# A change to a kernel

A Trainium2 kernel in Tile. Each change is traced through the code before it is run; then its result is given, and at the end why.

## The inputs

From the reference program:

~~~python
D_MODEL = 1024
BATCH = 1
SEQ = 1024
DEPTH = 1
SSD_D_INNER = 1024
SSD_HEAD_DIM = 64
SSD_HEADS = SSD_D_INNER // SSD_HEAD_DIM
SSD_GROUPS = 2
SSD_D_STATE = 128
SSD_CONV = 4
SSD_CHUNK = 128
SSD_CONV_DIM = SSD_D_INNER + 2 * SSD_GROUPS * SSD_D_STATE
SSD_NORM_EPS = 1e-5
DA_HEADS = 8
DA_HEAD_DIM = 64
DA_WIDTH = DA_HEADS * 2 * DA_HEAD_DIM
ROPE_THETA = 500000.0
ROPE_DIM = DA_HEAD_DIM // 4
Q_BLOCK = 128
SUBLN_EPS = 1e-5
D_FF = 2816
FFN_CONV = 3
N_BRANCH = 2
NORM_EPS = 1e-6
IN_SPLITS = (
    SSD_D_INNER,
    SSD_D_INNER + SSD_CONV_DIM,
    SSD_D_INNER + SSD_CONV_DIM + SSD_HEADS,
    SSD_D_INNER + SSD_CONV_DIM + SSD_HEADS + DA_WIDTH,
    SSD_D_INNER + SSD_CONV_DIM + SSD_HEADS + 2 * DA_WIDTH,
    SSD_D_INNER + SSD_CONV_DIM + SSD_HEADS + 3 * DA_WIDTH,
)
IN_WIDTH = SSD_D_INNER + SSD_CONV_DIM + SSD_HEADS + 3 * DA_WIDTH + N_BRANCH * D_MODEL
kernel_name = 'hybrid_ssd_diffattn_gated_convffn'
~~~

The reference program's inputs, by name, type and shape:

~~~text
x: float32 [1, 1024, 1024]
c: float32 [1, 1024]
w_ada: float32 [1, 1024, 6144]
b_ada: float32 [1, 6144]
pre_norm1_w: float32 [1, 1024]
w_in: float32 [1, 1024, 7696]
conv_ssd_w: float32 [1, 4, 1536]
conv_ssd_b: float32 [1, 1536]
dt_bias: float32 [1, 16]
a_log: float32 [1, 16]
d_skip: float32 [1, 16]
ssd_norm_w: float32 [1, 1024]
w_ssd_o: float32 [1, 1024, 1024]
lambda_q1: float32 [1, 64]
lambda_k1: float32 [1, 64]
lambda_q2: float32 [1, 64]
lambda_k2: float32 [1, 64]
subln_w: float32 [1, 128]
w_attn_o: float32 [1, 1024, 1024]
w_out: float32 [1, 1024, 1024]
post_norm1_w: float32 [1, 1024]
pre_norm2_w: float32 [1, 1024]
w_up: float32 [1, 1024, 5632]
conv_ffn_w: float32 [1, 3, 5632]
conv_ffn_b: float32 [1, 5632]
w_down: float32 [1, 2816, 1024]
post_norm2_w: float32 [1, 1024]
~~~

## The kernel

This version passes the check below. Parts that the changes do not touch are left out, as marked.

~~~python
import math
from collections import deque
from contextlib import ExitStack
import numpy as np
import concourse.bass as bass
import concourse.tile as tile
from concourse import mybir
from concourse._compat import with_exitstack
F32 = mybir.dt.float32
F32R = mybir.dt.float32r
AF = mybir.ActivationFunctionType
ALU = mybir.AluOpType
AX = mybir.AxisListType
P = 128
D = 1024
S = 1024
HALF = 512
KD = D // P
NH = 16
NFF = 22
# ... lines 21 to 32 left out
        self.of = {}
    def get(self, name, dtype=F32, shape=(P, D)):
        k = self.free_list.pop(0)
        t = self.pool.tile(list(shape), dtype, tag=f"s{k}", name=name, bufs=1)
        self.of[id(t)] = (k, t)
        return t
# ... lines 39 to 44 left out
    def put(self, *tiles):
        for t in tiles:
            k, _ = self.of.pop(id(t))
            self.free_list.append(k)
@with_exitstack
def kernel_body(ctx: ExitStack, tc: tile.TileContext, a: dict, out: bass.AP, dbg=None):
    nc = tc.nc
    V, A, G, T, SP = nc.vector, nc.scalar, nc.gpsimd, nc.tensor, nc.sync
    cp = ctx.enter_context(tc.tile_pool(name="cp", bufs=1))
    wp = ctx.enter_context(tc.tile_pool(name="wp", bufs=1))
    sp = ctx.enter_context(tc.tile_pool(name="sp", bufs=1))
    pp = ctx.enter_context(tc.tile_pool(name="pp", bufs=1, space=bass.MemoryType.PSUM))
    dp = ctx.enter_context(tc.tile_pool(name="dp", bufs=1, space=bass.MemoryType.DRAM))
    SL = Slots(sp, NSLOT)
    def const(name, shape, dtype=F32):
        return cp.tile(shape, dtype, tag=name, name=name)
    pairs_of_banks = ExitStack()
    pmm = pairs_of_banks.enter_context(tc.tile_pool(name="pmm", bufs=1, space=bass.MemoryType.PSUM))
    def ps_mm(name):
        return pmm.tile([P, 2, HALF], F32, tag="mm", name=name, bufs=2)
    def ps_wa(name):
        return pp.tile([P, HALF], F32, tag="wa", name=name, bufs=2)
    def ps_wb(name):
        return pp.tile([P, HALF], F32, tag="wb", name=name, bufs=1)
    def ps_wc(name):
        return pp.tile([P, HALF], F32, tag="wc", name=name, bufs=1)
    def split(hi, lo, raw):
        A.activation(hi, raw, AF.Copy)
        V.tensor_tensor(lo, raw, hi.bitcast(F32), op=ALU.subtract)
    def load_block(ap, name):
        raw = wp.tile([P, KD, P], F32, tag="wraw", name=f"{name}_raw", bufs=3)
        SP.dma_start(raw.rearrange("p k c -> p (k c)"), ap)
        hi = wp.tile([P, KD, P], F32R, tag="whi", name=f"{name}_hi", bufs=4)
        lo = wp.tile([P, KD, P], F32R, tag="wlo", name=f"{name}_lo", bufs=4)
# ... lines 79 to 81 left out
        raw = wp.tile([P, nk, w], F32, tag="wraw", name=f"{name}_raw", bufs=3)
        SP.dma_start(raw, src[k0 * P : (k0 + nk) * P, c0 : c0 + w].rearrange("(k p) c -> p k c", p=P))
        hi = wp.tile([P, nk, w], F32R, tag="whi", name=f"{name}_hi", bufs=4)
        lo = wp.tile([P, nk, w], F32R, tag="wlo", name=f"{name}_lo", bufs=4)
# ... lines 86 to 93 left out
    def block_half(ps, w, x, half):
        mm3(ps, [((w[0][:, k, :], w[1][:, k, :]), (x[k][half][:, 0, :], x[k][half][:, 1, :])) for k in range(KD)])
    def new_hl(name):
        return SL.get(name, F32R, (P, 2, HALF))
    def dump(name, ap):
        if dbg is not None and name in dbg:
# ... lines 100 to 111 left out
        V.tensor_scalar(dst, ss, mean_scale, eps, op0=ALU.mult, op1=ALU.add)
# ... lines 113 to 115 left out
    hT = [[new_hl(f"hT{k}_{h}") for h in range(2)] for k in range(KD)]
# ... lines 117 to 126 left out
    KH = KD // 2
# ... lines 128 to 135 left out
        A.activation(junk, xts[i], AF.Square, accum_out=ss1[:, i : i + 1])
    def square_v(i):
        V.scalar_tensor_tensor(prod, xts[i], 1.0, xts[i], op0=ALU.mult, op1=ALU.mult, accum_out=ss1[:, i : i + 1])
# ... lines 139 to 159 left out
        ps = next_bank(f"xtr{k}_{half}")
# ... lines 161 to 165 left out
        hi, lo = hT[k][half][:, 0, :], hT[k][half][:, 1, :]
        A.activation(hi, ps, AF.Identity, scale=a1[:, k : k + 1], bias=sh1[:, k : k + 1])
        A.activation(xh, ps, AF.Identity, scale=a1[:, k : k + 1], bias=sh1[:, k : k + 1])
        return lambda: V.tensor_tensor(lo, xh, hi.bitcast(F32), op=ALU.subtract)
    firsts = (("w_xbc", 0), ("w_xbc", 1), ("w_gate", 0))
    raw0 = [wp.tile([P, KD, P], F32, tag="wraw", name=f"wf{b}_raw", bufs=3) for b in range(3)]
    w0 = [[wp.tile([P, KD, P], F32R, tag=f"w{n}", name=f"wf{b}_{n}", bufs=4) for n in ("hi", "lo")] for b in range(3)]
# ... lines 173 to 190 left out
    with tc.manual_schedule(engines={EN.PE, EN.DVE, EN.Activation, EN.SP}):
# ... lines 192 to 249 left out
        last = (0, 1)
        for n, u in enumerate(units):
# ... lines 252 to 267 left out
            elif 3 < n < 7:
                first_low(n - 4, 4, 8)
            products(*last)
            last = u
        products(*last)
        SL.put(junk, *adat, srow, prod, *xts)
    order = (("b11", "X"), ("b21", "Z"), ("t2", "X"), ("t1", "Y"), ("t3", "X"), ("b22", "Y"), ("t4", "X"))
    pairs = [("gs", 4, 5), ("gs", 6, 7), ("qk", 2, 2)] + [("xbc", b, b + 1) for b in range(2, 12, 2)]
    HX = {"b11": [hT[k][0] for k in range(KH)], "b21": [hT[k + KH][0] for k in range(KH)], "b22": [hT[k + KH][1] for k in range(KH)]}
    b12 = [hT[k][1] for k in range(KH)]
    qscale = {"w_q": 0.125, "w_k": 1.0}
# ... lines 279 to 287 left out
    zd = [dp.tile([P, D], F32, tag=f"zd{i}", name=f"zd{i}") for i in range(8)]
    vd = [dp.tile([P, D], F32, tag=f"vd{i}", name=f"vd{i}") for i in range(8)]
    yd = [dp.tile([P, D], F32, tag=f"yd{i}", name=f"yd{i}") for i in range(8)]
    gsd = [dp.tile([P, S], F32, tag=f"gsd{j}", name=f"gsd{j}") for j in range(8)]
    gad = [dp.tile([P, S], F32, tag=f"gad{j}", name=f"gad{j}") for j in range(8)]
    msd = [dp.tile([P, S], F32, tag=f"msd{j}", name=f"msd{j}") for j in range(8)]
    atd = [dp.tile([P, S], F32, tag=f"atd{j}", name=f"atd{j}") for j in range(8)]
    x1d = [dp.tile([P, D], F32, tag=f"x1d{i}", name=f"x1d{i}") for i in range(8)]
    KF = NFF // 2
    gld = {n: dp.tile([P, KF, HALF], F32, tag=f"gld_{n}", name=f"gld_{n}") for n in ("a11", "a12", "a22")}
    gld |= {n: dp.tile([P, KF, 2, HALF], F32, tag=f"gld_{n}", name=f"gld_{n}") for n in ("s12", "s34")}
    wtd = {n: dp.tile([P, KF, 2, HALF], F32, tag=f"wtd_{n}", name=f"wtd_{n}") for n in ("12", "34")}
    qd = [dp.tile([P, S], F32, tag=f"qd{m}", name=f"qd{m}") for m in range(NH)]
    khd = [dp.tile([64, S], F32, tag=f"khd{m}", name=f"khd{m}") for m in range(NH)]
    kld = [dp.tile([64, S], F32, tag=f"kld{m}", name=f"kld{m}") for m in range(NH)]
# ... lines 303 to 308 stand in the diff
        if b < 2:
            pieces = [(8 * b + m, 0, 16 * m, 16) for m in range(8)]
        else:
            r = 0
            while r < P:
                m, d0 = divmod((b - 2) * P + r, 48)
                n = min(48 - d0, P - r)
                pieces.append((m, 16 + d0, r, n))
                r += n
        for m, d0, r, n in pieces:
            if kind == "w_q":
                SP.dma_start(qd[m][d0 : d0 + n, :], hi[r : r + n, :])
                SP.dma_start(qd[m][64 + d0 : 64 + d0 + n, :], lo[r : r + n, :])
            else:
                SP.dma_start(khd[m][d0 : d0 + n, :], hi[r : r + n, :])
                SP.dma_start(kld[m][d0 : d0 + n, :], lo[r : r + n, :])
    def gate_out(ps, half, dst):
        e = vev[:, half, :]
        A.activation(e, ps, AF.Tanh, scale=0.5)
        SP.dma_start(dst[:, half * HALF : (half + 1) * HALF], e)
    thirds = ((0, 346), (346, 346), (692, 348))
    z_raw, wz = [], []
    def fetch_z(c0, wdt, kp):
        raw = zraw[:, :, :wdt] if kp == 3 else wp.tile([P, 2, wdt], F32, tag="wraw", name=f"wz{c0}_{kp}_raw", bufs=3)
        SP.dma_start(raw, a["w_zdt"][2 * kp * P : (2 * kp + 2) * P, c0 : c0 + wdt].rearrange("(k p) c -> p k c", p=P))
        return raw
    def split_z(c0, wdt, kp, raw):
        hi = wp.tile([P, 2, wdt], F32R, tag="whi", name=f"wz{c0}_{kp}_hi", bufs=4)
        lo = wp.tile([P, 2, wdt], F32R, tag="wlo", name=f"wz{c0}_{kp}_lo", bufs=4)
        split(hi, lo, raw)
        return hi, lo
    xw, xhl, xbank = {}, {}, {}
    x_loads = [(n, m) for m in range(len(pairs)) for n in "fv"]
    def x_load():
        if not x_loads:
# ... lines 344 to 350 stand in the diff
        n = order[p][0]
        if n in ("b11", "b21"):
            return xw["f", m][:, p]
        if n == "t4":
            return xw["v", m][:, 1]
        i, j = {"t2": (0, 0), "t1": (0, 1), "t3": (1, 0), "b22": (1, 1)}[n]
        return sab[i][:, j]
    def x_split(m, p):
        i = 7 * m + p
        t = xhl[m, p] = wp.tile([P, 2, KH, P], F32R, tag=("whi", "wlo")[i % 2], name=f"xw{m}_{order[p][0]}", bufs=4)
        A.activation(t[:, 0], x_left(m, p), AF.Copy)
        V.tensor_tensor(t[:, 1], x_left(m, p), t[:, 0].bitcast(F32), op=ALU.subtract)
    def x_sum(m, i):
        if m >= len(pairs):
            return
        (a11, a12), (a21, a22) = [[xw[n, m][:, h] for h in range(2)] for n in "fv"]
        (s2, s1), (s3, s4) = [[t[:, h] for h in range(2)] for t in sab]
        o, x_, y_, op = ((s1, a21, a22, ALU.add), (s2, s1, a11, ALU.subtract), (s3, a11, a21, ALU.subtract), (s4, a12, s2, ALU.subtract))[i]
        V.tensor_tensor(o, x_, y_, op=op)
    def x_ahead(m, p):
        m, p = m + p // 7, p % 7
        if m < len(pairs):
            x_split(m, p)
            if p in (4, 6):
                x_load()
    def x_mms(m, p):
        n, bk = order[p]
        o, t = xbank[m][bk], xhl[m, p]
        first = p in (0, 1, 3)
        for k in range(KH):
            wh, wl = t[:, 0, k, :], t[:, 1, k, :]
            xh_, xl_ = HX[n][k][:, 0, :], HX[n][k][:, 1, :]
            T.matmul(o, wh, xh_, start=(k == 0 and first), stop=False, skip_group_check=not first)
            T.matmul(o, wh, xl_, start=False, stop=False, skip_group_check=not first)
            T.matmul(o, wl, xh_, start=False, stop=(k == KH - 1), skip_group_check=not first)
# ... lines 386 to 396 left out
    def ada_sum(load=True):
        nonlocal n_ada
        r, k = divmod(n_ada, KD)
        V.scalar_tensor_tensor(prod2, ada_of.pop(n_ada), 1.0, srow2, op0=ALU.mult, op1=ALU.mult, accum_out=mcol[:, r, k : k + 1])
# ... lines 401 to 405 left out
    def post(m, step):
        kind, *ij = pairs[m] if m >= 0 else ("xbc", 0, 1)
        n = step // 4
        b, c_ = ij[n], cgv[m % 2][n]
# ... lines 410 to 440 left out
    part = lambda t, k: t[k // 2][:, k % 2, :]
    with tc.manual_schedule(engines={EN.PE, EN.DVE, EN.Activation, EN.SP}):
        V.tensor_copy(sel, selr)
        vev = SL.get("vev", F32, (P, 2, HALF))
        cgv = [None, [SL.get(f"xc{n}1") for n in "gv"]]
# ... lines 446 to 449 left out
            gw[j] = wp.tile([P, KD, P], F32, tag="wraw", name=f"wgs{j}_raw", bufs=3)
            SP.dma_start(gw[j].rearrange("p k c -> p (k c)"), a["w_gate"][j])
        def gate_split(j):
            hi, lo = [wp.tile([P, KD, P], F32R, tag=f"w{n}", name=f"wgs{j}_{n}", bufs=4) for n in ("hi", "lo")]
# ... lines 454 to 459 left out
        def hi_of(n, k, src):
            A.activation(HX[n][k][:, 0, :], part(src, k), AF.Copy)
        def lo_of(n, k, src):
            V.tensor_tensor(HX[n][k][:, 1, :], part(src, k), HX[n][k][:, 0, :].bitcast(F32), op=ALU.subtract)
        def sub(o, x_, y_, k):
            V.tensor_tensor(part(o, k), part(x_, k), part(y_, k), op=ALU.subtract)
# ... lines 466 to 471 left out
        for half in range(2):
# ... lines 473 to 495 left out
        sab = [SL.get(f"xsab{i}", F32, (P, 2, KH, P)) for i in range(2)]
        for half in range(2):
# ... lines 498 to 510 left out
        evs_x = [SL.get(f"xevs{i}", F32, (P, 2, HALF)) for i in range(2)]
        cgv[0] = [SL.get(f"xc{n}0") for n in "gv"]
        for half in range(2):
            pg = gate_half(3, half)
            if half == 0:
# ... lines 516 to 518 left out
                x_split(0, 1)
            else:
                for i in range(4):
                    x_sum(0, i)
                x_split(0, 2)
            gate_out(pg, half, gsd[3])
# ... lines 525 to 527 left out
        pairs_of_banks.close()
        singles = ExitStack()
        pmx = singles.enter_context(tc.tile_pool(name="pmx", bufs=1, space=bass.MemoryType.PSUM))
        def ps_x(i, name):
            return pmx.tile([P, HALF], F32, tag=f"x{i}", name=name, bufs=1)
        for m, (kind, *_) in enumerate(pairs):
            last = m == len(pairs) - 1
            cg, cv = cgv[m % 2]
            x_, z_ = (0, 2) if m % 2 else (1, 3)
            bank = xbank[m] = {"X": ps_x(x_, f"xx{m}"), "Z": ps_x(z_, f"xz{m}")}
            ev_ = evs_x[m % 2]
            before = pairs[m - 1][0] if m > 0 else "xbc"
# ... lines 540 to 543 left out
            for p in range(7):
                if p == 3:
                    bank["Y"] = ps_wa(f"xy{m}")
                x_mms(m, p)
                if p == 0:
                    if m > 0:
                        x_sum(m, 3)
                    x_ahead(m, 3)
                    if m > 0:
                        A.copy(cgv[(m - 1) % 2][1][:, :HALF], xbank[m - 1]["X"])
                elif p == 1:
                    A.copy(ev_[:, 0, :], bank["X"])
                    if m > 0:
                        x_sum(m, 2)
                    x_ahead(m, 4)
                elif p == 2:
                    V.tensor_tensor(cg[:, :HALF], bank["Z"], ev_[:, 0, :], op=ALU.add)
                    x_ahead(m, 5)
                elif p == 3:
                    A.copy(ev_[:, 1, :], bank["X"])
                    x_ahead(m, 6)
                elif p == 4:
                    A.copy(ev_[:, 0, :], bank["Y"])
                    x_ahead(m, 7)
                elif p == 5:
                    V.tensor_tensor(cv[:, HALF:], bank["X"], ev_[:, 0, :], op=ALU.add)
                    x_sum(m + 1, 0)
                    x_ahead(m, 8)
                else:
                    V.tensor_tensor(cg[:, HALF:], bank["Y"], ev_[:, 1, :], op=ALU.add)
                    x_sum(m + 1, 1)
# ... lines 575 to 580 stand in the diff
                    ada_sum(n_ald < 14)
                    if n_ada == 14:
                        SL.put(*adas)
                if last:
                    SL.put(*HX[order[p][0]]) if order[p][0][0] == "t" else None
                    if p == 4:
                        for k in range(KH):
                            hT[k][1] = new_hl(f"b12_{k}")
                            SP.dma_start(hT[k][1].rearrange("p h t -> p (h t)").bitcast(F32), h12d[k])
                    if p == 3:
                        SL.put(*sab)
                    if p == 3:
                        zraw = SL.get("zraw", F32, (P, 2, HALF))
                    z_raw += [fetch_z(*thirds[0], kp) for kp in {1: (0,), 2: (1,), 3: (2, 3)}.get(p, ())]
                    for _ in range(max(0, p - 4)):
                        wz.append(split_z(*thirds[0], len(wz), z_raw.pop(0)))
        m = len(pairs) - 1
        A.copy(cgv[m % 2][1][:, :HALF], xbank[m]["X"])
        SL.put(*evs_x, *cgv[(m - 1) % 2])
# ... lines 600 to 605 left out
    def down_sums(k):
        (b11, b12), (b21, b22) = [(t[:, 0, :], t[:, 1, :]) for t in wdr[k % 2]]
        t1, t2, t3, t4 = wds[0][:, 0, :], wds[0][:, 1, :], wds[1][:, 0, :], wds[1][:, 1, :]
        V.tensor_tensor(t1, b12, b11, op=ALU.subtract)
        yield
        V.tensor_tensor(t2, b22, t1, op=ALU.subtract)
        SP.dma_start(wtd["12"][:, k, :, :], wds[0])
        yield
        V.tensor_tensor(t3, b22, b12, op=ALU.subtract)
        yield
        V.tensor_tensor(t4, b21, t2, op=ALU.subtract)
        SP.dma_start(wtd["34"][:, k, :, :], wds[1])
        down_load(k + 2)
        yield
    def all_sums():
        for k in range(KF):
            yield from down_sums(k)
# ... lines 623 to 632 left out
    acT = SL.get("acT", F32R, (P, S))
# ... lines 634 to 636 left out
    def decays_a():
        t0 = f(sp0_)
        t1 = sp1_
        x_ = f(dtr)
# ... lines 641 to 644 left out
        V.tensor_scalar(t1, t0, 2.0, None, op0=ALU.add)
# ... lines 646 to 648 left out
        V.tensor_tensor(t0, t0, t1, op=ALU.mult)
        yield
        V.tensor_tensor(t1, t0, t0, op=ALU.mult)
# ... lines 652 to 660 left out
        V.tensor_tensor(dtf, dtf, t0, op=ALU.mult)
        yield
        V.scalar_tensor_tensor(dtf, x_, 0.0, dtf, op0=ALU.max, op1=ALU.add)
# ... lines 664 to 683 left out
        for half in range(2):
# ... lines 685 to 690 left out
    def ada_row(r):
        c_ = (mcol[:, 0, :], sh2c, a2c, mcol[:, 3, :])[r]
# ... lines 693 to 699 left out
        ps, row = ps_wb(f"adar{r}"), sm2[:KD, 896 : 896 + P]
# ... lines 701 to 760 left out
    pairs_of_banks = ExitStack()
    pmm = pairs_of_banks.enter_context(tc.tile_pool(name="pmm2", bufs=1, space=bass.MemoryType.PSUM))
# ... lines 763 to 765 left out
    GW = HALF
# ... lines 767 to 783 left out
        for _ in range(min(n, len(bg))):
# ... lines 785 to 788 left out
        while tag not in finished:
# ... lines 790 to 792 left out
        raw = wp.tile([P, 2, HALF], F32, tag="wraw", name=f"wv{vh}_{kp}_raw", bufs=3)
# ... lines 794 to 796 left out
        hi = wp.tile([P, 2, HALF], F32R, tag="whi", name=f"wv{vh}_{kp}_hi", bufs=4)
        lo = wp.tile([P, 2, HALF], F32R, tag="wlo", name=f"wv{vh}_{kp}_lo", bufs=4)
# ... lines 799 to 843 left out
        for _ in range(n):
# ... lines 845 to 850 left out
    def chunk_in(u):
        c, g, tok, hs, gs, y = at_(u)
# ... lines 853 to 869 left out
    def chunk_decay(u):
        c, g, tok, hs, gs, y = at_(u)
# ... lines 872 to 876 left out
        for b4 in range(2):
# ... lines 878 to 881 left out
            A.activation(mv, mv, AF.Exp, scale=-1.0)
    def chunk_mask(u, b4):
        c, g, tok, hs, gs, y = at_(u)
        mv = M[g][:, 4 * b4 : 4 * b4 + 4, :]
        V.tensor_tensor(mv, mv, cbm[:, g : g + 1, :].broadcast_to([P, 4, P]), op=ALU.mult)
    def chunk_out(u, mask):
        c, g, tok, hs, gs, y = at_(u)
        po = prev[(c + 1) % 2]
        if c > 0:
            pq = ps_wc(f"po{c}_{g}")
            T.matmul(pq, CT[g][:, tok], po[:, g, :], start=True, stop=True)
            V.tensor_tensor(v3(tt[:, gs]), v3(pq), bc64(ea[:, c, hs]), op=ALU.mult)
        py = ps_wb(f"py{c}_{g}")
# ... lines 895 to 897 left out
        V.tensor_tensor(y[:, gs], py, y[:, gs], op=ALU.add)
        if c > 0:
            if c < 7:
                G.tensor_tensor(v3(prev[c % 2][:, g, :]), v3(po[:, g, :]), bc64(cd[:, c, hs]), op=ALU.mult)
            G.tensor_tensor(y[:, gs], y[:, gs], tt[:, gs], op=ALU.add)
    def chunk_state(u):
        c, g, tok, hs, gs, y = at_(u)
# ... lines 905 to 907 left out
        pst = ps_wc(f"pst{c}_{g}")
        T.matmul(pst, btok[:, g, :], xdd[:, gs], start=True, stop=True)
        if c > 0:
            V.tensor_tensor(pn[:, g, :], pst, pn[:, g, :], op=ALU.add)
        else:
            A.copy(pn[:, g, :], pst)
    def chunk_norm(c):
        y = yt[c % 2]
        def square():
            for g in range(2):
                gs = slice(g * GW, (g + 1) * GW)
                A.activation(zt[:, gs], y[:, gs], AF.Square, accum_out=ssy[:, c, g : g + 1])
            if c < 7:
                load_z(c + 1)
        def scale():
            for g in range(2):
                gs = slice(g * GW, (g + 1) * GW)
                V.tensor_scalar(y[:, gs], y[:, gs], ssy[:, c, g : g + 1], 0.5, op0=ALU.mult, op1=ALU.mult)
            SP.dma_start(yd[c], y)
        later(
            ("y", c),
            lambda: V.tensor_tensor(y, y, zt, op=ALU.mult),
            lambda: None,
            square,
            lambda: None,
            lambda: rstd_of(ssy[:, c, :], ssy[:, c, :], 1.0 / (4 * GW), 1e-5),
            lambda: None,
            lambda: None,
            scale,
        )
# ... lines 938 to 944 stand in the diff
            kind, b = seq[n]
            seq_w[n] = wp.tile([P, KD, P], F32, tag="wraw", name=f"{kind}{b}_raw", bufs=3)
            SP.dma_start(seq_w[n].rearrange("p k c -> p (k c)"), a[kind][b])
    load_z(0)
    wdr = [[SL.get(f"wdr{i}{j}", F32, (P, 2, HALF)) for j in range(2)] for i in range(2)]
    wds = [SL.get(f"wds{i}", F32, (P, 2, HALF)) for i in range(2)]
    sums_dn = all_sums()
    def sum_dn(u, n):
        if u not in (7, 8) or n > 1:
            next(sums_dn, None)
    with tc.manual_schedule(engines={EN.PE, EN.DVE, EN.Activation, EN.SP}):
        for k in range(2):
# ... lines 957 to 967 left out
        V.reduce_sum(lams, lamt, axis=AX.X)
        A.activation(lams, lams, AF.Exp)
        V.tensor_tensor(nlam, lams[:, 1:2], lams[:, 0:1], op=ALU.subtract)
# ... lines 971 to 974 left out
        for u in range(16):
# ... lines 976 to 998 left out
            if u == 11:
                assert next(sums_dn, None) is None
                SL.put(*wdr[0], *wdr[1], *wds)
                yr = [SL.get(f"yr{i}") for i in range(4)]
                ropc, rops = SL.get("ropc"), SL.get("rops")
                SP.dma_start(ropc, a["ropc"])
                SP.dma_start(rops, a["rops"])
                fetch_seq(0)
                fetch_seq(1)
            elif u == 12:
                load_y(0)
        fill(16 * KD)
        run_bg(len(bg))
    SL.put(*yt, xd, xdd, xtk, *M, *prev, tt, zt, acT, sm1, sm2, *xch, *BT, *CT)
    def load_qk(m, q_, khi_, klo_):
        SP.dma_start(q_.bitcast(F32), qd[m])
        for dst, src in ((khi_, khd), (klo_, kld)):
# ... lines 1016 to 1033 stand in the diff
    perm = [(i + 8) % 16 + 16 * (i // 16) for i in range(32)]
    def split_seq(n):
        if n < len(seq):
# ... lines 1037 to 1097 stand in the diff
    thl = [[SL.get(f"tq{n}{i}", F32R) for n in ("hi", "lo")] for i in range(2)]
    pt_ = [[SL.get(f"p{b}_{s}") for s in range(2)] for b in range(2)]
    aTs = [SL.get(f"aT{i}", F32, (P, 2, 4, P)) for i in range(1)]
    osb = SL.get("osb", F32, (P, 2, 4, P))
    gev = SL.get("gev", F32, (P, 2, HALF))
    ssum = const("ssum", [P, 2, 2])
    nmx = const("nmx", [P, 2, 2])
    rsm = const("rsm", [P, 2, 4, 2])
# ... lines 1106 to 1121 stand in the diff
        kind, j = blocks[n]
        raw = raws.pop(n)
        hi = wp.tile([P, KD, P], F32R, tag="whi", name=f"{kind}{j}_hi", bufs=4)
        lo = wp.tile([P, KD, P], F32R, tag="wlo", name=f"{kind}{j}_lo", bufs=4)
        splits[n] = hi, lo
        def part(k0):
            return lambda: V.tensor_tensor(lo[:, k0 : k0 + 4], raw[:, k0 : k0 + 4], hi[:, k0 : k0 + 4].bitcast(F32), op=ALU.subtract)
        def high(k0):
            return lambda: A.activation(hi[:, k0 : k0 + 4], raw[:, k0 : k0 + 4], AF.Copy)
        later(("w", n), high(0), high(4), part(0), part(4))
    def low_part(kind, b, half, ps, hi, lo):
        def f_():
            sl = slice(half * HALF, (half + 1) * HALF)
            V.scalar_tensor_tensor(lo[:, sl], ps, qscale[kind], hi[:, sl].bitcast(F32), op0=ALU.mult, op1=ALU.subtract)
            if half == 1:
# ... lines 1137 to 1144 stand in the diff
            need(("w", n))
            split_later(n + 1)
            w = splits.pop(n)
            for half in range(2):
                ps = ps_wa(f"{kind}p{j}_{half}")
                for k in range(KD):
                    xh_, xl_ = hT[k][half][:, 0, :], hT[k][half][:, 1, :]
                    T.matmul(ps, w[0][:, k, :], xh_, start=(k == 0), stop=False)
                    T.matmul(ps, w[0][:, k, :], xl_, start=False, stop=False)
                    T.matmul(ps, w[1][:, k, :], xh_, start=False, stop=(k == KD - 1))
                    if k < KD - 1:
                        yield
                hsl = slice(half * HALF, (half + 1) * HALF)
                if kind == "ga":
                    A.activation(gev[:, half, :], ps, AF.Tanh, scale=0.5)
                    SP.dma_start(gad[j][:, hsl], gev[:, half, :])
                else:
                    hi, lo = thl[n % 2]
                    A.activation(hi[:, hsl], ps, AF.Copy, scale=qscale[kind])
                    low_part(kind, j, half, ps, hi, lo)
                yield
    def load_heads(j):
        b = j % 2
        last = 2 + ((j + 1) * 96 - 1) // P
        if last > 2:
            need(("low", "w_k", last, 1))
        assert emitted["scores"] >= 8 * (j - 1) and emitted["values"] >= 8 * (j - 1)
        if j > 0:
            for s in range(2):
                load_qk(2 * j + s, qst[b][s], kst[b][s], klo[b][s])
# ... lines 1175 to 1177 left out
    def fill(n):
        for _ in range(n):
            next(stream, None)
    items = [(j, i) for j in range(8) for i in range(8)]
    def scores(t, behind=None):
        j, i = items[t]
        emitted["scores"] += 1
        qs_, ks_, kl = qst[j % 2], kst[j % 2], klo[j % 2]
        L, bq, tsl = (i + 1) * P, i % 2, slice(i * P, (i + 1) * P)
        pr = pt_[bq]
        dsl = slice(i * P, L)
        def mms(sc, s):
            for n0 in range(0, L, HALF):
                n1 = min(L, n0 + HALF)
                T.matmul(sc[:, n0:n1], qs_[s][:, tsl], ks_[s][:, n0:n1], start=True, stop=False)
                T.matmul(sc[:, n0:n1], qs_[s][:, tsl], kl[s][:, n0:n1], start=False, stop=True)
        if L <= HALF:
            sc = ps_mm(f"sc{j}_{i}")
            for s in range(2):
                mms(sc[:, s, :], s)
            if behind is not None:
                behind()
            V.tensor_tensor(sc[:, :, dsl], sc[:, :, dsl], maskneg[:, None, :].broadcast_to([P, 2, P]), op=ALU.add)
# ... lines 1201 to 1207 left out
        for s in range(2):
            sc = scs[s]
# ... lines 1210 to 1232 left out
        at = aTs[0][:, (k0 // 4 + i) % 2]
# ... lines 1234 to 1247 left out
    def norm_o(j, grp):
        po, r0 = po_of[j, grp], rsm[:, grp, :, 0]
        A.copy(ob, po)
        def first():
# ... lines 1252 to 1257 left out
        def second():
# ... lines 1259 to 1272 left out
        A.activation(oe, ptr, AF.Copy, scale=subw)
# ... lines 1274 to 1296 left out
            raw_ao[j] = wp.tile([P, KD, P], F32, tag="wraw", name=f"wao{j}_raw", bufs=3)
# ... lines 1298 to 1300 left out
            hi, lo = w_ao[j] = [wp.tile([P, KD, P], F32R, tag=f"w{n}", name=f"wao{j}_{n}", bufs=4) for n in ("hi", "lo")]
# ... lines 1302 to 1307 left out
    with tc.manual_schedule(engines={EN.PE, EN.DVE, EN.Activation, EN.Pool}):
        for _ in range(NFIRST - 6):
# ... lines 1310 to 1314 left out
        for t, (j, i) in enumerate(items):
# ... lines 1316 to 1323 left out
            if nxt:
                sc = scores(t + 1, first_turn)
# ... lines 1326 to 1395 left out
        gth = SL.get("gth2")
# ... lines 1397 to 1404 left out
        for j in range(KD):
# ... lines 1406 to 1427 left out
            for half in range(2):
                hsl = slice(half * HALF, (half + 1) * HALF)
# ... lines 1430 to 1445 left out
    order = (("b11", "X"), ("b21", "Z"), ("t2", "X"), ("t1", "Y"), ("t3", "X"), ("b22", "Y"), ("t4", "X"))
# ... lines 1447 to 1452 left out
    def w_load(n=1):
        nonlocal n_load
        for _ in range(n):
            if n_load == len(loads):
                return
            kind, m = loads[n_load]
            n_load += 1
            t = wt[kind, m] = wp.tile([P, 2, KH, P], F32, tag="wraw", name=f"wu{kind}{m}", bufs=3)
# ... lines 1461 to 1495 left out
    def w_sum(m, i):
# ... lines 1497 to 1500 left out
        o, x_, y_, op = ((s1, a21, a22, ALU.add), (s2, s1, a11, ALU.subtract), (s3, a11, a21, ALU.subtract), (s4, a12, s2, ALU.subtract))[i]
        V.tensor_tensor(o, x_, y_, op=op)
    def up_mms(m, p, ks=range(KH), end=KH - 1):
        n, bk = order[p]
        out_, t = banks[m][bk], hl[m, p]
        first = p in (0, 1, 3)
# ... lines 1507 to 1514 left out
    def up_conv(m, step):
        fb = fbs[m]
        cg, cv = cgv[m % 2]
        g_ = ug[m % 2]
        if step < 4:
            u, c_, b = ((g_, cg, fb), (uv, cv, NFF + fb))[step // 2]
# ... lines 1521 to 1528 left out
        V.tensor_tensor(g_, g_, uv, op=ALU.mult)
# ... lines 1530 to 1535 left out
    def up_gsum(m, i):
# ... lines 1537 to 1539 left out
        o, x_, y_, op = ((s1, l21, l22, ALU.add), (s2, s1, l11, ALU.subtract), (s3, l11, l21, ALU.subtract), (s4, l12, s2, ALU.subtract))[i]
        V.tensor_tensor(o, x_, y_, op=op)
# ... lines 1542 to 1556 left out
        half, q = divmod(i, 4)
# ... lines 1558 to 1583 left out
        V.tensor_scalar(x1, tm, r_, None, op0=ALU.mult)
    part = lambda t, k: t[k // 2][:, k % 2, :]
    col = lambda k: dict(scale=a2c[:, k : k + 1], bias=sh2c[:, k : k + 1])
    def first_half(k):
        ps = ps_wa(f"h2tr{k}_0")
        for q in range(4):
            T.transpose(ps[:, q * P : (q + 1) * P], xr[q][:, k * P : (k + 1) * P], ident)
        n, kk = ("b11", k) if k < KH else ("b21", k - KH)
# ... lines 1592 to 1600 left out
        ps = [ps_wa(f"h2tr{k}_1") if k % 2 == 0 else ps_wb(f"h2tr{k}_1"), ps_wa(f"h2tr{k + KH}_1") if k % 2 == 0 else ps_wc(f"h2tr{k + KH}_1")]
# ... lines 1602 to 1616 left out
        V.tensor_tensor(part(tbs, k), part(c22, k), part(r1s, k), op=ALU.subtract)
        high("t2", k, tbs)
    ev_of = lambda m, i: evs[m % 2][:, i, :]
    with tc.manual_schedule(engines={EN.PE, EN.DVE, EN.Activation, EN.Pool}):
# ... lines 1621 to 1741 left out
        cgv = [[SL.get(f"c{n}{i}") for n in ("g", "v")] for i in range(2)]
# ... lines 1743 to 1752 left out
            V.tensor_tensor(cgv[m][0][:, :HALF], banks[m]["Z"], ev_of(m, 0), op=ALU.add)
# ... lines 1754 to 1762 left out
            V.tensor_tensor(cgv[m][1][:, HALF:], banks[m]["X"], ev_of(m, 0), op=ALU.add)
# ... lines 1764 to 1786 left out
            V.tensor_tensor(cgv[m][0][:, HALF:], banks[m]["Y"], ev_of(m, 1), op=ALU.add)
# ... lines 1788 to 1794 left out
        sab = [SL.get(f"sab{i}", F32, (P, 2, KH, P)) for i in range(2)]
# ... lines 1796 to 1822 left out
            raw = wp.tile([P, 2, HALF], F32, tag="wraw", name=f"wd{n}_{kp}_raw", bufs=3)
# ... lines 1824 to 1862 left out
        for n, x_ in enumerate(early):
# ... lines 1864 to 1887 left out
                    V.tensor_tensor(cg[:, :HALF], bank["Z"], ev_of(m, 0), op=ALU.add)
# ... lines 1889 to 1896 left out
                    V.tensor_tensor(cv[:, HALF:], bank["X"], ev_of(m, 0), op=ALU.add)
# ... lines 1898 to 1900 left out
                    V.tensor_tensor(cg[:, HALF:], bank["Y"], ev_of(m, 1), op=ALU.add)
# ... lines 1902 to 1943 left out
        A.activation(junk, src, AF.Square, scale=1.0 / 32, accum_out=ssf[:, i, ch : ch + 1])
        if i < 4 or ch == 1:
            V.tensor_tensor(o, src, g2r[:, csl], op=ALU.mult)
    def write_out(i, src=None):
# ... lines 1948 to 1961 left out
        bank = dbank[bk]
        last = p == len(downs) - 1
# ... lines 1964 to 1994 left out
    blocks = lambda w: np.ascontiguousarray(
        w.reshape(8, 128, -1, 128).transpose(2, 1, 0, 3).reshape(w.shape[1] // 128, 128, 1024)
    )
    cols = lambda v: v.reshape(-1, 128).T
    w_in = f("w_in")
    z, xbc, dtc, q, k, v, gates = np.split(w_in, [1024, 2560, 2576, 3600, 4624, 5648], axis=1)
# ... lines 2001 to 2013 left out
    ropc = np.tile(np.concatenate([cs, cs]), (8, 1))
    rops = np.tile(np.concatenate([-sn, sn]), (8, 1))
# ... lines 2016 to 2052 left out
~~~

## The check

Each version is built for the chip and then run in the instruction-level simulator with its race detector on. The run must end, and the outputs must be finite and agree with the reference within bounds. A version can fail by a data race, a semaphore race, a deadlock, NaN or inf, wrong values, a read of memory that it has not written, or a refusal by the build. The simulator fills memory that was never written with NaN and refuses most reads of bytes that still belong to an earlier tile. Tile gives a tile its slot at its first write; tiles of one tag take their slots in the order in which the code first writes them, while other ready work may be reordered; a deadlock over slots is found when the kernel is built.

## Change 1, to the kernel above

~~~diff
--- before.py
+++ after.py
@@ -303,6 +303,9 @@
     rowd = [dp.tile([1, D], F32, tag=f"rowd{i}", name=f"rowd{i}") for i in range(4)]
     xcd = dp.tile([P, 8, KD, P], F32, tag="xcd", name="xcd")
     h12d = [dp.tile([P, S], F32, tag=f"h12d{k}", name=f"h12d{k}") for k in range(KH)]
+    h_out = [(k, 0) for k in range(KD)] + [(k, 1) for k in range(KH, KD)]
+    hd = {kh: dp.tile([P, S], F32, tag=f"hd{kh[0]}_{kh[1]}", name=f"hd{kh[0]}_{kh[1]}") for kh in h_out}
+    hd |= {(k, 1): h12d[k] for k in range(KH)}
     def store_qk(kind, b, hi, lo):
         hi, lo = hi.bitcast(F32), lo.bitcast(F32)
         pieces = []
@@ -344,7 +347,7 @@
             return
         n, m = x_loads.pop(0)
         kind, i, j = pairs[m]
-        src = {"gs": ("w_gate", "w_gate"), "xbc": ("w_xbc", "w_xbc"), "qk": ("w_q", "w_k")}[kind]["fv".index(n)]
+        src = {"gs": ("w_gate", "w_gate"), "xbc": ("w_xbc", "w_xbc"), "qk": ("w_q", "w_k"), "so": ("w_ssd_o", "w_ssd_o")}[kind]["fv".index(n)]
         t = xw[n, m] = wp.tile([P, 2, KH, P], F32, tag="wraw", name=f"xw{n}{m}", bufs=3)
         SP.dma_start(t.rearrange("p h k c -> p (h k c)"), a[src][(i, j)["fv".index(n)]])
     def x_left(m, p):
@@ -575,6 +578,9 @@
                     x_ahead(m, 9)
                 for st in steps_at[before].get(p, ()):
                     post(m - 1, st)
+                if 4 <= m < 7 and p % 2 == 0:
+                    k, half = h_out[4 * (m - 4) + p // 2]
+                    SP.dma_start(hd[k, half], hT[k][half].rearrange("p h t -> p (h t)").bitcast(F32))
                 if m == 0 and p == 5:
                     A.activation(srow2, srow2, AF.Silu)
                 if p < {1: 7, 2: 4, 3: 3}.get(m, 0):
@@ -938,7 +944,7 @@
     def load_y(half):
         for q in range(4):
             SP.dma_start(yr[q], yd[4 * half + q])
-    seq = [("w_q", 0), ("w_k", 0), ("w_q", 1), ("w_k", 1)] + [("w_ssd_o", j) for j in range(8)]
+    seq = [("w_q", 0), ("w_k", 0), ("w_q", 1), ("w_k", 1)]
     seq_w = {}
     def fetch_seq(n):
         if n < len(seq):
@@ -1016,18 +1022,27 @@
             for r in range(2):
                 SP.dma_start(dst[64 * r : 64 * r + 64, :].bitcast(F32), src[m])
     SL.put(vev)
-    yT = [[None] * 2 for _ in range(KD)]
+    y11, y21, y12, y22 = [[SL.get(f"ys{n}_{i}", F32, (P, 2, HALF)) for i in range(2)] for n in ("11", "21", "12", "22")]
+    for n in ("b11", "b21"):
+        HX[n] = [new_hl(f"y{n}_{k}") for k in range(KH)]
     n_turn = 0
     def turn_y(k, half):
-        yT[k][half] = new_hl(f"yT{k}_{half}")
         nonlocal n_turn
+        c, kk = divmod(k, KH)
         ps = (ps_wa, ps_wb, ps_wa, ps_wc)[n_turn % 4](f"ytr{k}_{half}")
         n_turn += 1
         for q in range(4):
             T.transpose(ps[:, q * P : (q + 1) * P], yr[q][:, k * P : (k + 1) * P], ident)
         nw = vec[:, V_SN + k : V_SN + k + 1]
-        A.activation(yT[k][half][:, 0, :], ps, AF.Copy, scale=nw)
-        V.scalar_tensor_tensor(yT[k][half][:, 1, :], ps, nw, yT[k][half][:, 0, :].bitcast(F32), op0=ALU.mult, op1=ALU.subtract)
+        if half == 0:
+            n, src = (("b11", y11), ("b21", y21))[c]
+            A.activation(HX[n][kk][:, 0, :], ps, AF.Copy, scale=nw)
+            A.activation(part(src, kk), ps, AF.Copy, scale=nw)
+            lo_of(n, kk, src)
+        elif c == 0:
+            V.scalar_tensor_tensor(part(y12, kk), ps, nw, part(y11, kk), op0=ALU.mult, op1=ALU.subtract)
+        else:
+            A.activation(part(y22, kk), ps, AF.Copy, scale=nw)
     hi, lo = [SL.get(f"th{n}", F32R) for n in ("hi", "lo")]
     qf = SL.get("qf")
     sw = SL.get("sw")
@@ -1037,61 +1052,208 @@
             raw = seq_w[n]
             seq_w[n] = [wp.tile([P, KD, P], F32R, tag=f"w{x_}", name=f"{seq[n][0]}{seq[n][1]}_{x_}", bufs=4) for x_ in ("hi", "lo")]
             split(*seq_w[n], raw)
-    def rope(kind, b, ps):
-        A.activation(qf, ps.rearrange("p h t -> p (h t)"), AF.Copy, scale=qscale[kind])
-        V.stream_shuffle(sw, qf, perm)
-        G.tensor_tensor(qf, qf, ropc, op=ALU.mult)
+    def rope_in(n, dst):
+        A.activation(dst, ps_of[n].rearrange("p h t -> p (h t)"), AF.Copy, scale=qscale[seq[n][0]])
+    def rope(n, q_):
+        V.stream_shuffle(sw, q_, perm)
+        yield
+        G.tensor_tensor(q_, q_, ropc, op=ALU.mult)
         V.tensor_tensor(sw, sw, rops, op=ALU.mult)
-        V.tensor_tensor(qf, qf, sw, op=ALU.add)
-        split(hi, lo, qf)
-    turns = [((0, 1), (2, 3, 4)), ((5, 6, 7), ()), ((0, 1), (2, 3)), ((4, 5), (6, 7))]
+        yield
+        V.tensor_tensor(q_, q_, sw, op=ALU.add)
+        A.activation(hi, q_, AF.Copy)
+        yield
+        V.tensor_tensor(lo, q_, hi.bitcast(F32), op=ALU.subtract)
+        store_qk(*seq[n], hi, lo)
+        yield
+    def rope_now(n):
+        rope_in(n, qf)
+        for _ in rope(n, qf):
+            pass
+    blocks = [(kind, b) for b in (3, 4, 5) for kind in ("w_q", "w_k")] + [("ga", 0)]
+    blocks += [(kind, b) for b in (6, 7) for kind in ("w_q", "w_k")] + [("ga", g) for g in range(1, 8)]
+    raws, splits = {}, {}
+    def fetch(n):
+        if n < len(blocks):
+            kind, j = blocks[n]
+            raws[n] = wp.tile([P, KD, P], F32, tag="wraw", name=f"{kind}{j}_raw", bufs=3)
+            SP.dma_start(raws[n].rearrange("p k c -> p (k c)"), a["w_gate"][8 + j] if kind == "ga" else a[kind][j])
+    def h_back(n):
+        for _ in range(n):
+            half, k = divmod(n_back[0], KD)
+            n_back[0] += 1
+            hT[k][half] = new_hl(f"hb{k}_{half}")
+            SP.dma_start(hT[k][half].rearrange("p h t -> p (h t)").bitcast(F32), hd[k, half])
+    n_back = [0]
+    m0 = len(pairs)
+    pairs = pairs + [("so", 2 * i, 2 * i + 1) for i in range(4)]
+    x_loads.extend((n, m) for m in range(m0, len(pairs)) for n in "fv")
+    turns = {(0, 0): (0, 1), (0, 1): (2, 3, 4), (1, 0): (5, 6, 7), (1, 1): (0, 4), (2, 0): (1, 5, 2), (3, 0): (6, 3, 7)}
+    ps_of = {}
     with tc.manual_schedule(engines={EN.PE, EN.DVE, EN.Activation, EN.SP}):
         split_seq(0)
-        old = None
-        for n in range(4):
-            fetch_seq(n + 2)
-            ps = ps_mm(f"{seq[n][0]}p{seq[n][1]}")
-            for half in range(2):
-                block_half(ps[:, half, :], seq_w[n], hT, half)
-                if half == 0:
-                    if old is not None:
-                        rope(*old)
-                    split_seq(n + 1)
-                for k in turns[n][half]:
-                    turn_y(k, n // 2)
-                if n == 1 and half == 0:
-                    load_y(1)
-                if half == 0 and old is not None:
-                    store_qk(*old[:2], hi, lo)
-            old = (*seq[n], ps)
-        SL.put(*yr)
-        gths = [SL.get(f"gth{i}") for i in range(2)]
-        mouts = [SL.get(f"mout{i}") for i in range(2)]
-        SP.dma_start(gths[0], gsd[0])
-        for j in range(8):
-            gth, mout = gths[j % 2], mouts[j % 2]
-            fetch_seq(j + 6)
-            if j + 1 < 8:
-                SP.dma_start(gths[(j + 1) % 2], gsd[j + 1])
-            ps = ps_mm(f"so{j}")
-            block_half(ps[:, 0, :], seq_w[j + 4], yT, 0)
-            if j == 0:
-                rope(*old)
-                store_qk(*old[:2], hi, lo)
-                SL.put(hi, lo, ropc, rops, qf, sw)
-                qst, kst, klo = [[[SL.get(f"{n}0_{s}", F32R) for s in range(2)]] for n in ("qst", "kst", "klo")]
-            split_seq(j + 5)
-            block_half(ps[:, 1, :], seq_w[j + 4], yT, 1)
-            for half in range(2):
-                hsl = slice(half * HALF, (half + 1) * HALF)
-                V.scalar_tensor_tensor(mout[:, hsl], gth[:, hsl], 1.0, ps[:, half, :], op0=ALU.add, op1=ALU.mult)
-            if j in (3, 4):
-                s = j - 3
-                load_qk(s, qst[0][s], kst[0][s], klo[0][s])
-            SP.dma_start(msd[j], mout)
-    SL.put(*gths, *mouts)
-    for k in range(KD):
-        SL.put(*yT[k])
+        for n, half in ((0, 0), (0, 1), (1, 0), (1, 1), (2, 0), (3, 0), (2, 1), (3, 1)):
+            if half == 0:
+                if n < 2:
+                    fetch_seq(n + 2)
+                else:
+                    x_load()
+                ps_of[n] = ps_mm(f"{seq[n][0]}p{seq[n][1]}")
+            block_half(ps_of[n][:, half, :], seq_w[n], hT, half)
+            if (n, half) in ((0, 0), (1, 0), (2, 0)):
+                split_seq(n + 1)
+            if half == 0 and n in (1, 2):
+                rope_now(n - 1)
+            for k in turns.get((n, half), ()):
+                turn_y(k, 0 if (n, half) < (1, 1) else 1)
+            if (n, half) == (1, 0):
+                load_y(1)
+            elif (n, half) == (3, 0):
+                SL.put(*yr)
+                for k in range(KD):
+                    SL.put(hT[k][0])
+                yt2 = [SL.get(f"yt2_{i}", F32, (P, 2, HALF)) for i in range(2)]
+                sab = [SL.get(f"ysab{i}", F32, (P, 2, KH, P)) for i in range(2)]
+                for n_ in ("t2", "t1"):
+                    HX[n_] = [new_hl(f"y{n_}_{k}") for k in range(KH)]
+                for k in range(KH):
+                    sub(yt2, y22, y12, k)
+                    hi_of("t2", k, yt2)
+                x_load()
+                for k in range(KH):
+                    lo_of("t2", k, yt2)
+                x_split(m0, 0)
+                x_load()
+            elif (n, half) == (2, 1):
+                x_split(m0, 1)
+                for i in range(2):
+                    x_sum(m0, i)
+                for k in range(KH):
+                    hi_of("t1", k, y12)
+                x_split(m0, 2)
+                for k in range(KH):
+                    lo_of("t1", k, y12)
+                for i in range(2, 4):
+                    x_sum(m0, i)
+        SL.put(*y12)
+        for k in range(KD):
+            SL.put(hT[k][1])
+        for n_ in ("t3", "b22"):
+            HX[n_] = [new_hl(f"y{n_}_{k}") for k in range(KH)]
+        evs_x = [SL.get(f"yevs{i}", F32, (P, 2, HALF)) for i in range(2)]
+        rope_in(2, qf)
+        for k in range(KH):
+            sub(y11, yt2, y11, k)
+            hi_of("t3", k, y11)
+        cgv, gths = None, None
+        ropes = None
+        def out_so(n, sl, src):
+            c_, g_ = cgv[n], gths[n]
+            V.scalar_tensor_tensor(c_[:, sl], g_[:, sl], 1.0, src, op0=ALU.add, op1=ALU.mult)
+        first, second = slice(0, HALF), slice(HALF, S)
+        for m in range(m0, len(pairs)):
+            j = 2 * (m - m0)
+            last = m == len(pairs) - 1
+            if m == m0 + 1:
+                pairs_of_banks.close()
+                singles = ExitStack()
+                pmx = singles.enter_context(tc.tile_pool(name="pmx2", bufs=1, space=bass.MemoryType.PSUM))
+            x_, z_ = (0, 2) if m % 2 else (1, 3)
+            bank = xbank[m] = {"X": ps_wb(f"sx{m}"), "Z": ps_wc(f"sz{m}")} if m == m0 else {"X": ps_x(x_, f"sx{m}"), "Z": ps_x(z_, f"sz{m}")}
+            ev_ = evs_x[m % 2]
+            for p in range(7):
+                if p == 3:
+                    bank["Y"] = ps_wa(f"sy{m}")
+                x_mms(m, p)
+                if p == 0:
+                    if m > m0:
+                        out_so(1, first, xbank[m - 1]["X"])
+                        SP.dma_start(msd[j - 1], cgv[1])
+                        x_sum(m, 3)
+                    x_ahead(m, 3)
+                    if m == m0:
+                        for k in range(KH):
+                            lo_of("t3", k, y11)
+                elif p == 1:
+                    A.copy(ev_[:, 0, :], bank["X"])
+                    if m > m0:
+                        x_sum(m, 2)
+                    x_ahead(m, 4)
+                    if m == m0:
+                        SL.put(*y11)
+                        for k in range(KH):
+                            hi_of("b22", k, y22)
+                            lo_of("b22", k, y22)
+                        SL.put(*y22)
+                    if m == m0:
+                        cg, cv = cgv = [SL.get(f"sc{n}") for n in "gv"]
+                elif p == 2:
+                    V.tensor_tensor(cg[:, :HALF], bank["Z"], ev_[:, 0, :], op=ALU.add)
+                    x_ahead(m, 5)
+                    if m == m0:
+                        for k in range(KH):
+                            sub(y21, y21, yt2, k)
+                        SL.put(*yt2)
+                        HX["t4"] = [new_hl(f"yt4_{k}") for k in range(KH)]
+                        for k in range(KH):
+                            hi_of("t4", k, y21)
+                elif p == 3:
+                    A.copy(ev_[:, 1, :], bank["X"])
+                    x_ahead(m, 6)
+                    if m == m0:
+                        for k in range(KH):
+                            lo_of("t4", k, y21)
+                        SL.put(*y21)
+                        qf2 = SL.get("qf2")
+                        rope_in(3, qf2)
+                        gths = [SL.get(f"gth{i}") for i in range(2)]
+                    for n in range(2):
+                        SP.dma_start(gths[n], gsd[j + n])
+                elif p == 4:
+                    A.copy(ev_[:, 0, :], bank["Y"])
+                    x_ahead(m, 7)
+                elif p == 5:
+                    V.tensor_tensor(cv[:, HALF:], bank["X"], ev_[:, 0, :], op=ALU.add)
+                    x_sum(m + 1, 0)
+                    x_ahead(m, 8)
+                    out_so(1, second, cv[:, second])
+                else:
+                    V.tensor_tensor(cg[:, HALF:], bank["Y"], ev_[:, 1, :], op=ALU.add)
+                    x_sum(m + 1, 1)
+                    x_ahead(m, 9)
+                    out_so(0, slice(0, S), cg)
+                    SP.dma_start(msd[j], cg)
+                if m == m0 and p == 4:
+                    ropes = [rope(2, qf), rope(3, qf2)]
+                while ropes and (m, p) != (m0, 6):
+                    if next(ropes[0], 0) == 0:
+                        ropes.pop(0)
+                        continue
+                    break
+                if ropes == []:
+                    ropes = None
+                    SL.put(hi, lo, ropc, rops, qf, qf2, sw)
+                if last:
+                    if p == 0:
+                        fetch(0)
+                    elif p == 3:
+                        SL.put(*sab)
+                        fetch(1)
+                    SL.put(*HX[order[p][0]])
+                    if p < 3:
+                        h_back(4)
+                    elif p == 3:
+                        qst, kst, klo = [[[SL.get(f"{n}0_{s}", F32R) for s in range(2)]] for n in ("qst", "kst", "klo")]
+                    elif p > 4:
+                        load_qk(p - 5, qst[0][p - 5], kst[0][p - 5], klo[0][p - 5])
+                elif m == len(pairs) - 2 and p == 5:
+                    h_back(4)
+        out_so(1, first, xbank[m]["X"])
+        SP.dma_start(msd[7], cgv[1])
+    SL.put(*gths, *cgv, *evs_x)
+    singles.close()
+    pairs_of_banks = ExitStack()
+    pmm = pairs_of_banks.enter_context(tc.tile_pool(name="pmm3", bufs=1, space=bass.MemoryType.PSUM))
     vt = [SL.get(f"vt{i}", F32, (P, 8, P)) for i in range(2)]
     for t, n in ((qst, "qst"), (kst, "kst"), (klo, "klo")):
         t.append([SL.get(f"{n}1_{s}", F32R) for s in range(2)])
@@ -1106,16 +1268,8 @@
     coef = const("coef", [P, 2])
     sso = const("sso", [P, 4])
     sqt = const("sqt", [P, 4])
-    blocks = [(kind, b) for b in (3, 4, 5) for kind in ("w_q", "w_k")] + [("ga", 0)]
-    blocks += [(kind, b) for b in (6, 7) for kind in ("w_q", "w_k")] + [("ga", g) for g in range(1, 8)]
     emitted = {"scores": 0, "values": 0}
-    raws, splits = {}, {}
     finished.clear()
-    def fetch(n):
-        if n < len(blocks):
-            kind, j = blocks[n]
-            raws[n] = wp.tile([P, KD, P], F32, tag="wraw", name=f"{kind}{j}_raw", bufs=3)
-            SP.dma_start(raws[n].rearrange("p k c -> p (k c)"), a["w_gate"][8 + j] if kind == "ga" else a[kind][j])
     def split_later(n):
         if n >= len(blocks):
             return
@@ -1137,8 +1291,6 @@
                 store_qk(kind, b, hi, lo)
         bg.appendleft((("low", kind, b, half), f_))
     def dense_stream():
-        fetch(0)
-        fetch(1)
         split_later(0)
         for n, (kind, j) in enumerate(blocks):
             fetch(n + 2)
~~~

### Trace

1. The diff, hunk by hunk.
 - `h_out` and `hd`: 12 new DRAM tiles [P, S], plus the four `h12d` aliases.
 - `x_load`: a source for kind "so".
 - `4 <= m < 7 and p % 2 == 0`: DMA stores of `hT` into `hd`.
 - `seq`: cut to four entries.
 - `turn_y`: writes the slots `y11`, `y21`, `y12`, `y22` and `HX` b11/b21 instead of `yT`.
 - `rope`: becomes a generator; `blocks`, `fetch`, `raws`, `splits` move up; `h_back` is new.
 - Main block: the ssd_o product becomes four Strassen-like pairs, m = 8..11. These use tags "wraw" (3 bufs), "whi"/"wlo" (4), banks wa/wb/wc and `pmx2`.
 - Tail: the old definitions and the two early `fetch` calls go.

2. Saves of `hT`. For m=4, p=0,2,4,6 give indices 0..3; m=5 gives 4..7; m=6 gives 8..11. `h_out` has 8+4 = 12 entries. The tiles are `hT[k][0]` for all k and `hT[k][1]` for k=4..7, which are the b11, b21 and b22 operands. They are still read by `x_mms` at m=7, and `HX` t-tiles are other slots. The printed loop replaces only `hT[k][1]` for k<4, and those come from `h12d`. `h_back` is called with 4 at m=10 p=5 and with 4 at m=11 p=0,1,2, sixteen in all, one for each (half, k). This closes.

3. Slots. Start: hT 16, yr 4, ropc/rops 2, ys 8, b11/b21 8, and hi, lo, qf, sw 4, which is 42. At (3,0): minus 12, plus yt2 2, sab 2, t2/t1 8, again 42. After the loop: minus 10, plus t3/b22 8 and evs 2, which is 42. At m=8, p=1: minus y11 and y22 (4), plus cgv 2, so 40. At p=2: minus 2 plus 4, so 42. At p=3: minus 2, plus qf2 1 and gths 2, so 43. `NSLOT` stands in left-out lines. The passing chunk phase holds hT 16, wdr 4, wds 2, vev, and the list put afterwards (yt 2, xd, xdd, xtk, M 2, prev 2, tt, zt, acT, sm1, sm2, BT 2, CT 2, `xch`). That is at least 41 plus the length of `xch`. No fault can be shown here.

4. PSUM. The four `ps_mm` tiles of `ps_of` use two bufs. `ps_of[2]` is first written at (2,0), after `rope_now(0)` at (1,0). `ps_of[3]` is first written at (3,0), after `rope_now(1)` at (2,0). `ps_of[2]` is read by `rope_in(2, qf)` and `ps_of[3]` by `rope_in(3, qf2)` at m=8 p=3, before `pairs_of_banks.close()` at m=9. Pair 8 uses wb, wc and wa, and later pairs use x0..x3 through the rebound `pmx`. No two live tiles share a bank. This closes.

5. Rope generator. `next(...)` yields None, and None == 0 is false, so one step runs per p; exhaustion gives 0, which pops. The second rope writes `hi` only after the first rope's `store_qk`, and Tile orders the reuse. This closes.

6. The "wraw" tag, three bufs. Before the extension `x_loads` is empty: 16 entries against 16 calls from `x_ahead(m, 4)` and `x_ahead(m, 6)` for m=0..7, besides whatever was loaded beforehand. The eight new entries are f8, v8, f9, v9, f10, v10, f11, v11. Calls in program order:
 - (2,0), `else: x_load()`: f8. (3,0) start: v8.
 - (3,0), after `hi_of("t2", ...)`: f9.
 - (3,0), after `x_split(m0, 0)`: v9.
 The four `seq` raws have all been split by the end of (2,0). When v9 is asked for, f8, v8 and f9 fill the three bufs, so v9 waits for f8.

7. Does v9 alone hang? The readers of f8 are `x_split(m0, 0)`, `x_split(m0, 1)` and `x_sum(m0, 1..3)`, all by the end of (2,1). They run on Activation and DVE and need no later SP transfer. v9 then goes ahead on f8's buffer. This one closes.

8. The next loads. At m=8 p=1, `x_ahead(8, 4)` issues f10. Live: v8, f9, v9. The last reader of v8 is the t4 split, `x_left` returning `xw["v", m][:, 1]`, in `x_ahead(8, 6)` at p=3. Between p=1 and that split, do Activation or DVE need an SP transfer queued after f10? The work is `lo_of`, `hi_of`, `sub`, an add, copies and splits over data already on chip. So f10 proceeds after p=3's split.

9. In the same call `x_ahead(8, 6)`, the `x_load()` that follows issues v10. Live: f9, v9, f10. The readers of f9:
 - `x_split(9, 0)` from `x_ahead(8, 7)` at p=4, and `x_split(9, 1)` from `x_ahead(8, 8)` at p=5.
 - `x_sum(9, 1)` reads a11, at m=8 p=6.
 - `x_sum(9, 3)` reads a12, at m=9 p=0.
 - `x_sum(9, 2)` reads a11, at m=9 p=1.
 v9 lives longer still (its t4 half is split at m=9 p=3), and so does f10. So v10 cannot get a buffer before the DVE runs `x_sum(9, 2)` of m=9 p=1.

10. What stands behind v10 on SP? Still at m=8 p=3, after `x_ahead(m, 6)`: `SP.dma_start(gths[n], gsd[j + n])` for n=0,1. The block is `tc.manual_schedule(engines={EN.PE, EN.DVE, EN.Activation, EN.SP})`, which names SP, so these transfers follow v10 in SP's written order. They are not issued until v10 has its buffer.

11. What does the DVE need before `x_sum(9, 2)`? At m=8 p=5 it has `out_so(1, second, cv[:, second])`, which reads `gths[1]`. At p=6 `out_so(0, slice(0, S), cg)` reads `gths[0]`. The DVE is in the named set too, so its order holds: `out_so` at m=8 p=5 comes before `x_sum(9, 3)` and `x_sum(9, 2)`. The Trainium skill (PSUM page) also states that VectorE's queue is strict FIFO.

12. The cycle: v10 waits for the release of f9; that release waits for `x_sum(9, 2)` on the DVE; that stands behind `out_so(1, ...)` of m=8; that waits for the `gths[1]` transfer; that stands behind v10 on SP. No other tile of "wraw" can free first, since v9 and f10 end later than f9.

13. Is the count of loads ahead the cause? The older loop's `x_ahead` fits three tiles ahead: at p=1 `x_sum(m, 3)` and `x_sum(m, 2)` have already read f_m when the load after `x_split(m, 4)` wants its buffer. With four ahead, each of these loads asks for a buffer one load too early. The older loop has no printed DVE read of an SP load placed behind it at p=3; the new one has `gths`. At m=9 p=3 v11 against f10 would show the same cycle.

14. Remaining places. `fetch(0)` and `fetch(1)` at m=11 p=0 and p=3 precede `split_later(0)`, and the removed calls in `dense_stream` match them. `h_back` writes slots freed by earlier puts. Neither is reached.

15. Weighing. Slots, banks, saved `hT` and rope order show no provable fault. The circular wait over the three "wraw" buffers needs no unlucky timing; it follows from the written order of SP and DVE. The forecast is a deadlock, reported over slots when the kernel is built. The reservation is how strictly the builder keeps SP's order.

Verdict before the run: it deadlocks (chance of passing: 8 in 100).

### Result

The version deadlocked.

~~~text
DeadlockException: Deadlock detected!
Tile vt0_5600 (needed by I-5625, InstDMACopy from kernel.py::1328) is waiting for a slot of tag 's8' of pool 'sp' (bufs=1); all of that tag's slots are held by yt1_1_4859.
Tile vt1_5601 (needed by I-5960, InstDMACopy from kernel.py::1328) is waiting for a slot of tag 's10' of pool 'sp' (bufs=1); all of that tag's slots are held by yt1_2_4860.
Tile xwv10_5060 (needed by I-5061, InstDMACopy from kernel.py::352) is waiting for a slot of tag 'wraw' of pool 'wp' (bufs=3); all of that tag's slots are held by xwf10_5003, xwf9_4870, xwv9_4879.
If the tiles on a line above must be live at the same time, raise bufs= for their tag or give some of them another tag.
  line 2201, in kernel: with tile.TileContext(nc) as tc:
~~~

## Trying a fix

Steps 9 to 13 found this. The message's `xwv10_5060` is v10, and the three holders are f10, f9 and v9. The `vt0` and `vt1` lines follow from it: their slots stay with `yt1` tiles that pair 11 still reads. A repair must load one tile less ahead.

~~~diff
--- before.py
+++ after.py
@@ -1124,5 +1124,4 @@
                     lo_of("t2", k, yt2)
                 x_split(m0, 0)
-                x_load()
             elif (n, half) == (2, 1):
                 x_split(m0, 1)
~~~

Only f8, v8 and f9 now precede pair 8. Its `x_ahead(m, 4)` loads v9 over f8, and its `x_ahead(m, 6)` loads f10 over v8. v10 comes after both sums that read f9. Nine calls cover eight entries; v11 arrives at m=10, p=1, before `x_sum(11, 0)`. `fetch(0)` finds v10's buffer free. A second fault in the slots, banks or values that the deadlock hid remains the risk. Chance of passing: 80 in 100.

The patched version passed the check.

The run confirms that removing the one `x_load()` lets the build finish and the outputs agree; the patched version was not run on a chip. It cures the circular wait; in exchange v9 and each later load of the four new pairs comes one `x_load()` call later. "Must load one tile less" is too strong: issuing the `gths` transfers first would also break this cycle, untested. "Both sums" should be three, with `x_sum(9, 1)`; "nine calls" should be eleven, counting m=11.

## Why change 1 failed

A load may stand ahead of other transfers on its queue only if the last reader of the buffer it takes over can run without them. The rule comes from the written order on SP and DVE, both named in `manual_schedule`. The message names v10 and its three holders; the link through `gths` is read from the code.

Before the change, each weight tile of the ssd_o product was split before the DVE step that read `gths`. The older pair loop reads no `gths`. Its `ada_sum` does read other tiles on DVE, and how those are loaded stands in left-out lines.

On a chip. The build stops while the instructions are being ordered, so no program exists and nothing reaches a chip.

The trace in hindsight. Steps 6 and 8 to 12 decided it, and they hold: the load count, the readers of f9 and the two queue orders.

Step 3 could not form the slot limit because `NSLOT` is left out; the patched version, with the same slot calls, settles that doubt. Step 15 left open how strictly SP's order is kept; the deadlock fits strict order. Step 5 says that one rope step runs per p; the loop skips m=8 p=6, and nothing turns on it. The second instance in step 13, v11 against f10, was never reached. In the patched version v11 comes at m=10 p=1, after `x_sum(10, 2)`, so that cycle is absent too. The `vt0` and `vt1` lines were not foreseen, but they follow from the stall.

To carry over. When a prefetch is moved earlier under a manual schedule, find the last reader of the buffer it must take over. Check that this reader can run without any transfer queued behind the prefetch, counting what stands ahead of it on its engine and what it needs from other engines.
